# A change to a kernel

A Trainium2 kernel in raw Bass. Each change is traced through the code before it is run; then its result is given, and at the end why.

## The inputs

From the reference program:

~~~python
D_MODEL = 1024
BATCH = 1
SEQ = 512
DEPTH = 1
CHUNK = 64
HEAD_DIM = 64
D_A = 384
HEADS_A = D_A // HEAD_DIM
D_B = 256
HEADS_B = D_B // HEAD_DIM
D_C = 384
HEADS_C = D_C // HEAD_DIM
D_MIX = D_A + D_B + D_C
IN_COLS = 2 * D_A + 3 * D_B + 2 * D_C
CONV_A_WIDTH = 31
CONV_B_WIDTH = 3
SG_BLOCK = 128
PEER_HEADS = 8
D_KEY = 256
N_KEYS = 128
N_EXPERTS = N_KEYS * N_KEYS
TOPK = 16
PEER_BLOCK = 128
PLE_DIM = 256
EPS = 1e-6
D_MIX_2 = D_MODEL
SB_HEADS = 8
SB_HEAD_DIM = 64
SB_WIDTH = SB_HEADS * SB_HEAD_DIM
POOL_WINDOWS = (2, 4, 8, 16)
POOL_GROUPS = len(POOL_WINDOWS)
POOL_WIDTH = D_MIX_2 - SB_WIDTH
POOL_GROUP_DIM = POOL_WIDTH // POOL_GROUPS
IN_PROJ_COLS = 3 * SB_WIDTH + POOL_WIDTH
Q_BLOCK = 128
N_MEM = 256
MEM_HEADS = 4
MEM_HEAD_DIM = D_MODEL // MEM_HEADS
N_EXPERTS_2 = 32
TOP_K = 4
D_FF = D_MODEL
SWIGLU_LIMIT = 7.0
SWIGLU_ALPHA = 1.702
MOE_BLOCK = 128
RMS_EPS = 1e-5
_drawn_inputs = setup_inputs
def setup_inputs(seed=0):
    out = dict(first_inputs(seed))
    for name, value in second_inputs(seed + 1).items():
        if name != "x":
            out[name + "_2"] = value
    return out
def setup_inputs(seed=0):
    import zlib
    import numpy as np
    out = dict(_drawn_inputs(seed))
    spreads = {}
    factors = {'ln_c_b': 2.682,
     'g_mem_q_2': 2.695,
     'b_expert_in_2': 8.0,
     'b_expert_out_2': 8.0,
     'ln_a_b': 2.706,
     'g_ple': 2.695,
     'g_ffn': 3.083}
    for name, (base, spread) in spreads.items():
        noise = np.random.default_rng([zlib.crc32(name.encode()), seed]).standard_normal(out[name].shape)
        drawn = base * np.exp(spread * noise) if base else spread * noise
        out[name] = jnp.asarray(drawn.astype(out[name].dtype))
    for name, factor in factors.items():
        out[name] = (out[name] * factor).astype(out[name].dtype)
    return out
~~~

## The kernel

This version passes the check below. Parts that the changes do not touch are left out, as marked.

~~~python
from contextlib import ExitStack
from itertools import chain
import numpy as np
import concourse.bass as bass
from concourse import mybir
ALU = mybir.AluOpType
ACT = mybir.ActivationFunctionType
F32 = mybir.dt.float32
BF16 = mybir.dt.bfloat16
F16 = mybir.dt.float16
I32 = mybir.dt.int32
U32 = mybir.dt.uint32
AX = mybir.AxisListType.X
P = 128
S = 512
# ... lines 16 to 18 left out
NC = 512
# ... lines 20 to 55 left out
for _name, _w in (("ident", P), ("lt", P), ("gt", P), ("ones", P), ("bones", P), ("wsmask", P),
# ... lines 57 to 68 left out
def constants():
# ... lines 70 to 77 left out
    put("gt", p > m)
    put("ones", 1.0)
# ... lines 80 to 92 left out
        self.at = {label: start + i + 1 for i, label in enumerate(self.labels)}
# ... lines 94 to 97 left out
def build(nc, t, out):
    ctx = ExitStack()
    with ctx:
# ... lines 101 to 115 left out
        bank = ctx.enter_context(nc.psum_tensor("banks", [P, 8, NC], F32))
        def const(name, lo=0, hi=None):
            o, w = _C[name]
            return cst[:, o + lo:o + (w if hi is None else hi)]
# ... lines 120 to 122 left out
        ident = const("ident")
# ... lines 124 to 136 left out
        at = {"pe": 0, "dve": 0, "act": 0, "pool": 0, "late": 0, "row": 0}
# ... lines 138 to 141 left out
        def cols(w, lo, n=NC, k=KD):
# ... lines 143 to 160 left out
        class Projection:
# ... lines 162 to 192 left out
            def square(self, eng, i):
# ... lines 194 to 196 left out
                nc.scalar.activation(stat[:, 8 + i:9 + i], stat[:, i:i + 1], ACT.Sqrt, scale=1.0 / D,
                                     bias=const("eps", self.eps_col, self.eps_col + 1)).then_inc(act_done, 1)
            def add(self, eng, i, n):
                eng.wait_ge(pe_done, self.pe["p", i, n])
                hv = h[:, i, n * NC:(n + 1) * NC]
# ... lines 202 to 214 left out
        def region(lo, n):
            return X[:, lo:lo + n]
# ... lines 217 to 235 left out
        assert o <= 4 * KD * NC
# ... lines 237 to 242 left out
        dvl = []
# ... lines 244 to 249 left out
        with nc.Block() as block:
# ... lines 251 to 260 left out
            def _(eng):
                for i in range(NT):
# ... lines 263 to 267 left out
                    nc.scalar.activation(stat[:, 4 + i:5 + i], stat[:, i:i + 1], ACT.Sqrt, scale=1.0 / D,
                                         bias=const("eps", 0, 1)).then_inc(act_done, 1)
# ... lines 270 to 341 left out
        def mixer_scalar(eng):
            for j, (_, _, c, tt) in enumerate(jobs):
# ... lines 344 to 353 left out
                if j == VJ + 2:
                    eng.wait_ge(dve_done, dv["vvar"])
                    nc.scalar.activation(s24, s24, ACT.Sqrt, scale=1.0 / HD, bias=const("eps", 0, 1))\
# ... lines 357 to 360 left out
            nc.scalar.activation(zT[:, VAL:VAL + TA, FIRST], bank[:, 3, 0:TA * P].rearrange("p (c m) -> p c m", c=TA), ACT.Sqrt,
                                 bias=const("eps", 0, 1)).then_inc(act_done, 1)
# ... lines 363 to 370 left out
            for c in range(TA):
                eng.wait_ge(pe_done, pe["av", 1, c])
                nc.scalar.activation(zT[:, VAL + c, OTHERS], bank[:, 4 + c, 0:S - P], ACT.Sqrt,
                                     bias=const("eps", 0, 1)).then_inc(act_done, 1)
# ... lines 375 to 453 left out
        def mixer_tensor(eng):
# ... lines 455 to 468 left out
            def mix(i):
                for tt in range(NT):
                    for half in range(2):
                        hd = 2 * i + half
                        mm = nc.tensor.matmul(bank[half * HD:(half + 1) * HD, i, tt * P:(tt + 1) * P],
# ... lines 474 to 477 left out
            for c in range(TA):
                eng.wait_ge(dve_done, dv["tap", WA - 1, c])
                mm = nc.tensor.matmul(bank[:, 4 + c, :], const("bones"), acc[:, c, :], start=True, stop=True)
# ... lines 481 to 486 left out
            for c in range(TA):
                mm = nc.tensor.matmul(bank[:, 3, c * P:(c + 1) * P], const("bones"), zT[:, GATE + c, FIRST], start=True, stop=True)
# ... lines 489 to 492 left out
            for c in range(TA):
                nc.tensor.matmul(bank[:, 4 + c, 0:S - P], const("bones"), zT[:, GATE + c, OTHERS], start=True, stop=True).then_inc(pe_done, 1)
        def mixer_gpsimd(eng):
            eng.wait_ge(late_in, mixer_at)
            eng.tensor_tensor(wsT[:, :, :], wsT[:, :, :],
                              const("wsmask").rearrange("p (o i) -> p o i", o=1).to_broadcast([P, HC, P]),
# ... lines 499 to 555 left out
        iota16 = const("iota", 0, TOPK).rearrange("p (o i) -> p o i", o=1).to_broadcast([P, 2 * TOPK, TOPK])
# ... lines 557 to 573 left out
        def spread_at(tt, half, hd, g):
            first = tt * GK + half * HT + IN_HALF.index((g, 4 * hd))
# ... lines 576 to 587 left out
        HEAD = [("half", i, j) for j in range(NBEST) for i in range(2)] + ["kf", "cand"] + [("best", j) for j in range(NBEST)]
# ... lines 589 to 599 left out
        TOP = {}
# ... lines 601 to 676 left out
        po = steps("pool", ["hi", "r1", "mid", "r2", "lo", "midc"])
# ... lines 678 to 683 left out
        def split_biases(eng):
# ... lines 685 to 689 left out
            eng.wait_ge(pool_done, po["r1"])
# ... lines 691 to 728 left out
        W = 2 * P
# ... lines 730 to 732 left out
        LAST = PASSES - 1
# ... lines 734 to 774 left out
        outT = [low, high[:, :, 0:P], high[:, :, P:W]]
        rows1 = [of_k(region(0, 2 * D), 2), of_k(region(0, D), 1), of_k(words[:, 3 * D:4 * D], 1)]
        rows2 = [rows1[0], of_k(region(4096, D), 1), rows1[2]]
        gates2 = [of_k(words[:, 2 * D:4 * D], 2), of_k(region(D, D), 1), of_k(words[:, 2 * D:3 * D], 1)]
        pT = [of_k(extra[:, 2 * D:2 * D + 2 * w], 2) for w in WS]
        wpool = of_k(extra[:, 2 * D:2 * D + 2 * W], 4)
        Ks = [of_k(region(10240, 4 * W), 4), of_k(region(13632, 4 * P), 4), of_k(region(14336, 4 * P), 4)]
        Vs = [of_k(region(2048, 2 * NC), 2), of_k(region(12032, NC), 1), of_k(region(14848, NC), 1)]
        q2 = [of_k(region(3072, 4 * w), 4) for w in WS]
        LU = [w + PADU for w in WS]
        uT = [of_k(region(12544, 4 * n), 4) for n in LU]
        kmT = of_k(region(8192, KD * NMEM), KD)
        vm = of_k(extra[:, 0:2 * D], TM)
        memT = high
        prob = [region(o, len(x) * MH * NMEM).rearrange("p (t h m) -> p t h m", t=len(x), h=MH) for o, x in zip((4096, 0, 5120), TILES)]
        mem_row = [low[:, 4 * i:4 * i + 4, :] for i in range(TM)]
        OFFS = [[0, W], [0, P, 2 * P], [0, P, 2 * P, 3 * P]]
        WIDTH = [[W, P], [P, P, P], [P, P, P, P]]
        ZW = [3 * P, 3 * P, 4 * P]
        NG = SBH // 2
        KEY_TILE = [(0, 0), (0, 1), (1, 0), (2, 0)]
        zs = [[region(0, 2 * ZW[0])]] * LAST + [[wring[1][:, i * D:(i + 1) * D] for i in range(2)]]
        sp_ = [[region(768, 2 * ZW[0])]] * LAST + [[wring[1][:, (2 + i) * D:(3 + i) * D] for i in range(2)]]
        wt = [[region(11264, 2 * ZW[0])]] * LAST + [[region(i * D, D) for i in range(2)]]
        pooled = [of_k(region(4096, 4 * w), 4) for w in WS]
        pl = [[region(o + i * n, n) for i in range(2)] for o, n in zip((5120, 5120, 4608), LU)]
        def flat(x):
            return x.rearrange("p (h c) -> p h c", h=2)
# ... lines 803 to 812 stand in the diff
        def value_part(i):
            x, j = KEY_TILE[i]
            return Vs[x][:, j, :]
# ... lines 816 to 821 stand in the diff
                return const("lt").rearrange("p (a o n) -> p a o n", a=1, o=1).to_broadcast([P, 2, 2, P])
            return const("lt").rearrange("p (o n) -> p o n", o=1).to_broadcast([P, 2, P])
        sqs = [[q2[s][:, k, :] for k in range(4)] + [pooled[s][:, g, :] for g in range(4)] for s in range(PASSES)]
        dev = [[zs[s][0][:, WS[s]:2 * WS[s]], zs[s][0][:, 0:WS[s]]] for s in range(PASSES)]
        NORMS = ["n1", "f", "n2", "n3", "n4"]
        def norm_col(name, s):
            return 0 if name == "nm" else 6 + 6 * NORMS.index(name) if s == 0 else 36 + 15 * (s - 1) + 3 * NORMS.index(name)
        mx, nmx, rs, ri = ([stat[:, 96 + 8 * i:104 + 8 * i]] + [stat[:, 66 + 4 * i:70 + 4 * i]] * LAST for i in range(4))
        POOL_AT = 1
        pel, acl, dvl, pol = [], [], [], []
        def tiles_of(s):
            return range(len(TILES[s]))
        def squared_labels(name, s):
            return [(name + "q", s, i) for i in tiles_of(s)] + [(name + "d", s)]
        def scaled_labels(name, s):
            return [(name + "r", s)] + [(name + "s", s, i) for i in tiles_of(s)]
        def turned_labels(name, s):
            return [(name, s, i, hf) for i in tiles_of(s) for hf in range(2)]
        def unit_labels(name, ss, us=range(4)):
            return [(name, s, u) for u in us for s in ss]
        def norm_labels(name, s, turned=True):
            acl.extend(squared_labels(name, s))
            dvl.extend(scaled_labels(name, s))
            if turned:
                pel.extend(turned_labels(name, s))
                dvl.extend(turned_labels(name + "o", s))
        def score_labels(s):
            n = 2 * len(TILES[s])
# ... lines 850 to 856 left out
        for s in range(PASSES):
# ... lines 858 to 869 left out
                    sc, xp, mxl, pr = score_labels(s2)
                    pel += sc
                    acl += xp
                    dvl += mxl
                for s2 in TOGETHER:
                    dvl += score_labels(s2)[3]
            norm_labels("n1", s)
            pel += [("pg", s, u) for u in range(4)]
            pel += [("e", s, i, n) for i in tiles_of(s) for n in range(2)]
            acl += [("pg", s, u) for u in range(4)]
            dvl += [x for i in tiles_of(s) for x in (("em", s, i, 0), ("em", s, i, 1), ("ha", s, i))]
            norm_labels("f", s, False)
            if s == LAST:
                pel += [(kind, s2, k) for kind, s2 in (("pt", 0), ("pt", 1), ("ov", 0)) for k in range(MH)]
                acl += [("pt", s2, k) for s2 in TOGETHER for k in (1, 3)]
                dvl += [("pt", s2, k) for s2 in TOGETHER for k in (0, 2)]
            acl += squared_labels("n2", s)
            dvl += scaled_labels("n2", s)
            if s == LAST:
                acl += [("ov", 0, 1), ("ov", 0, 3)]
                dvl += [("ov", 0, 0), ("ov", 0, 2)]
            pel += turned_labels("n2", s)
            dvl += turned_labels("n2o", s)
            pel += [("in2", s, u) for u in range(BEFORE_Z[s])] + [("z", s, 0)] + [("in2", s, u) for u in range(BEFORE_Z[s], 8)]
            acl += [("in2", s, u) for u in range(BEFORE_SOFT[s])] + [("ab", s, 0), ("ex", s, 0), ("ln", s, 0)]
            acl += [("in2", s, u) for u in range(BEFORE_SOFT[s], 8)]
            dvl += [("zc", s, 0)]
            if s == LAST:
# ... lines 898 to 904 stand in the diff
                here, nxt, g = it < NG, it + 1 < NG, it - POOL_AT
                if s < LAST:
                    pel += [("a", s, it)] + ([("z", s, it + 1)] if nxt else []) + [("pool", s, it), ("o", s, it)]
                    acl += ([("sq", s, it - 1)] if it else []) + [("w", s, it)]
                    acl += [("ab", s, it + 1), ("ex", s, it + 1), ("ln", s, it + 1)] if nxt else []
                    acl += [("po", s, it), ("sq", s, 4 + it)]
                    dvl += [("t1", s, it), ("t2", s, it)] + ([("zc", s, it + 1)] if nxt else []) + [("wm", s, it)]
                    dvl += ([("sp", s, it + 1), ("mk", s, it + 1)] if nxt else []) + [("oc", s, it)]
                else:
                    pel += ([("z", s, it + 1)] if nxt else []) + FILL.get(it, []) + ([("a", s, it)] if here else []) + ([("o", s, it - 1)] if it else [])
                    pel += ([("pool", s, g)] if 0 <= g < 4 else []) + (["psum"] if it == NG else [])
                    acl += [("sq", s, it - 2)] if it >= 2 else []
# ... lines 917 to 923 stand in the diff
            dvl += [("prec", s)] + [("sn", s, k) for k in range(4, 8)] + [("srec", s)] + [("sn", s, k) for k in range(4)]
        s = LAST
        pel += unit_labels("o2", [s]) + unit_labels("mo", TOGETHER, [2]) + turned_labels("n3", s) + unit_labels("mq", [s])
        acl += squared_labels("n3", s) + unit_labels("mq", [s])
        dvl += unit_labels("o2", [s]) + scaled_labels("n3", s) + unit_labels("mo", TOGETHER, [2]) + turned_labels("n3o", s)
        sc, xp, mxl, pr = score_labels(s)
        pel += sc + unit_labels("mo", TOGETHER, [3]) + [(kind, s, k) for kind in ("pt", "ov") for k in range(MH)]
        acl += xp + [(kind, s, k) for kind in ("pt", "ov") for k in (1, 3)]
        dvl += mxl + pr + unit_labels("mo", TOGETHER, [3]) + [(kind, s, k) for kind in ("pt", "ov") for k in (0, 2)]
        pel += unit_labels("mo", [s], range(2)) + [x for s2 in TOGETHER for x in turned_labels("n4", s2)]
        pel += unit_labels("mo", [s], range(2, 4)) + turned_labels("n4", s)
        for s2 in range(PASSES):
            acl += squared_labels("n4", s2)
        dvl += [x for s2 in TOGETHER for x in scaled_labels("n4", s2)] + unit_labels("mo", [s], range(2))
        dvl += [x for s2 in TOGETHER for x in turned_labels("n4o", s2)] + unit_labels("mo", [s], range(2, 4))
        dvl += scaled_labels("n4", s) + turned_labels("n4o", s)
        for s in range(PASSES):
            pol += [("pad", s)] + [x for g in range(4) for x in [("win", s, g, i) for i in range(g + 1)] + [("mean", s, g), ("edge", s, g), ("less", s, g)]]
        mid_at = {"pe": Steps(0, pel), "act": Steps(0, acl), "dve": Steps(0, dvl), "pool": Steps(0, pol)}
        mid_pe, mid_act, mid_dve, mid_pool = sem("mid_pe"), sem("mid_act"), sem("mid_dve"), sem("mid_pool")
        mid_sem = {"pe": mid_pe, "act": mid_act, "dve": mid_dve, "pool": mid_pool}
        emitted = {"pe": 0, "act": 0, "dve": 0, "pool": 0}
        def when(e, label):
            return mid_sem[e], mid_at[e][label]
        def did(e, label):
            emitted[e] += 1
            assert mid_at[e][label] == emitted[e], (e, label)
            return 1
        DURING_RING, AFTER_RING, ASIDE_RING = [2, 3, 4, 5, 6, 7], list(range(8)), [0, 1]
        owner, turn, placed_in = {}, {}, {}
        rotation = {}
        def claim(use, b, parts, emptied):
# ... lines 956 to 959 left out
            placed_in[use] = b
        WHOLE = [(0, r) for r in range(2)]
        TWO = [(i, r) for i in range(2) for r in range(2)]
        for use in pel:
            name, s = use[0], use[1]
            if name in ("z", "a"):
                emptied = ("dve", ("zc" if name == "z" else "t2", s, use[2]))
# ... lines 967 to 1019 left out
        for tt in range(NT):
            searched[tt] = TOP["head", tt, PH - 1]["half", 1, NBEST - 1]
# ... lines 1022 to 1028 left out
        def mid_square(eng, name, s, src, junk, ready, eps_col):
# ... lines 1030 to 1037 left out
            nc.scalar.activation(stat[:, c + n:c + 2 * n], stat[:, c:c + n], ACT.Sqrt, scale=1.0 / D, bias=const("eps", eps_col, eps_col + 1))\
              .then_inc(mid_act, did("act", (name + "d", s)))
        def mid_scale(eng, name, s, src, dst, by_row):
# ... lines 1041 to 1043 left out
            nc.vector.reciprocal(stat[:, c + 2 * n:c + 3 * n], stat[:, c + n:c + 2 * n]).then_inc(mid_dve, did("dve", (name + "r", s)))
            eng.wait_ge(*when("dve", (name + "r", s)))
            for i in range(n):
# ... lines 1047 to 1051 left out
                ins.then_inc(mid_dve, did("dve", (name + "s", s, i)))
        def mid_turned(eng, name, s, gain, dst):
            for i in tiles_of(s):
                yield due_of(name, s) + 2 + LAG[s]
                for hf in range(2):
                    eng.wait_ge(*when("pe", (name, s, i, hf)))
                    b4 = of_k(bank[:, placed_in[name, s, i, hf], :], 4)
# ... lines 1059 to 1063 left out
                    ins.then_inc(mid_dve, did("dve", (name + "o", s, i, hf)))
        def begin(eng, use):
            for e, label in turn[use]:
                eng.wait_ge(*when(e, label))
            return placed_in[use]
        def mid_turn(eng, name, s, part):
            for i in tiles_of(s):
                yield due_of(name, s) + 1 + LAG[s]
                eng.wait_ge(*when("dve", (name + "s", s, i)))
                for hf in range(2):
                    b = begin(eng, (name, s, i, hf))
                    for k in range(4):
                        mm = nc.tensor.transpose(bank[:, b, k * P:(k + 1) * P], part(i, 4 * hf + k), ident)
                    mm.then_inc(mid_pe, did("pe", (name, s, i, hf)))
        def product(eng, name, s, u, src, by_token, ready):
# ... lines 1079 to 1081 left out
            for j in range(len(TILES[s]) if by_token else 2):
                if j == 0 or len(TILES[s]) > 1:
                    yield unit_due(name, s, u, j)
                if j == 0:
# ... lines 1086 to 1088 left out
                    b = begin(eng, use)
# ... lines 1090 to 1096 left out
            mm.then_inc(mid_pe, did("pe", use))
        def by_rows(use):
            n = len(TILES[use[1]])
            return of_k(bank[:, placed_in[use], 0:n * W], n)
        def by_columns(use):
            return of_k(bank[:, placed_in[use], 0:2 * WS[use[1]]], 2)
# ... lines 1103 to 1167 left out
        def mid_gpsimd(eng, s):
# ... lines 1169 to 1182 left out
            for g, win in enumerate(WINS):
# ... lines 1184 to 1202 left out
                if s == 0:
                    eng.tensor_tensor(dst[:, 0:PADU], src[:, PADU:2 * PADU], const("rcount", g * PADU, (g + 1) * PADU), ALU.mult)\
# ... lines 1205 to 1242 left out
        def early_pe(eng, s, mo=None):
# ... lines 1244 to 1246 left out
            for i in tiles_of(s):
                yield due_of("e", s)
                if i == 0:
                    eng.wait_ge(pT_in, 16 * (s + 1))
                    eng.wait_ge(unit_in[unit_at["pe", s, 0][0]], unit_at["pe", s, 0][1])
                for n in range(2):
                    b = begin(eng, ("e", s, i, n))
                    for k in range(2):
                        mm = nc.tensor.matmul(bank[:, b, :], pT[s][:, k, i * P:(i + 1) * P],
                                              unit_words(("pe", s, 0))[:, k * D + n * NC:k * D + (n + 1) * NC], start=k == 0, stop=k == 1)
                    mm.then_inc(mid_pe, did("pe", ("e", s, i, n)))
            if s == LAST:
                for s2 in TOGETHER:
                    yield from turned_prob_pe(eng, s2)
                yield from values_pe(eng, 0)
            yield from mid_turn(eng, "n2", s, row_part(rows1[s]))
            def z_of(g):
                b = begin(eng, ("z", s, g))
                for i in range(len(WIDTH[s])):
                    for at_, hd in enumerate((2 * g, 2 * g + 1)):
                        r = hd % 2 * HD
                        mm = nc.tensor.matmul(bank_part(s, b, at_, i), key_part(i)[r:r + HD, hd // 2, :],
                                              q2[s][r:r + HD, hd // 2, WS[s] - WIDTH[s][i]:WS[s]], start=True, stop=True)
                mm.then_inc(mid_pe, did("pe", ("z", s, g)))
            for u in range(8):
                if u == BEFORE_Z[s]:
                    yield due_of("at", s)
                    eng.wait_ge(*when("act", ("in2", s, 3)))
# ... lines 1275 to 1280 stand in the diff
                for at_ in range(2):
                    for i in range(n):
                        for j in range(i, n):
                            dst = bank_part(s, b, at_, i)[:, WIDTH[s][i] - WIDTH[s][j]:]
                            mm = nc.tensor.matmul(dst, const("gt") if j == i else const("ones"), seg(s, sp_[s][g % len(sp_[s])], at_, j),
                                                  start=j == i, stop=j == n - 1, skip_group_check=True)
                mm.then_inc(mid_pe, did("pe", ("a", s, g)))
            def result_of(g):
                eng.wait_ge(*when("dve", ("wm", s, g)))
                b = begin(eng, ("o", s, g))
                n = len(WIDTH[s])
                for i in range(n):
                    for at_, hd in enumerate((2 * g, 2 * g + 1)):
                        r = hd % 2 * HD
                        lo = WS[s] - WIDTH[s][i]
                        mm = nc.tensor.matmul(bank[r:r + HD, b, lo:lo + WIDTH[s][i]], value_part(i)[:, hd * HD:(hd + 1) * HD],
                                              seg(s, wt[s][g % len(wt[s])], at_, i), start=i == 0, stop=i == n - 1, skip_group_check=True)
                mm.then_inc(mid_pe, did("pe", ("o", s, g)))
            def pooled_by(g):
                if g == 0:
                    eng.wait_ge(wpool_in, 16 * (s + 1))
                eng.wait_ge(*when("pool", ("less", s, g)))
                b = begin(eng, ("pool", s, g))
                nc.tensor.matmul(bank[:, b, 0:WS[s]], wpool[:, g, :], pooled[s][:, g, :], start=True, stop=True)\
                  .then_inc(mid_pe, did("pe", ("pool", s, g)))
            def squares(name, ks):
                for k in ks:
                    eng.wait_ge(*when("act", ("sq", s, k)))
                    if k % 4 == 0:
                        b = begin(eng, (name, s))
                    mm = nc.tensor.matmul(bank[:, b, 0:WS[s]], const("ones"), sqs[s][k], start=k % 4 == 0, stop=k % 4 == 3)
                mm.then_inc(mid_pe, did("pe", (name, s)))
# ... lines 1313 to 1350 left out
            for ks in (range(4, KD), range(4)):
# ... lines 1352 to 1354 left out
                for u in range(4):
                    unit = ("o2", s, u)
                    if ks[0]:
                        eng.wait_ge(unit_in[unit_at[unit][0]], unit_at[unit][1])
                        begin(eng, unit)
                    for k in ks:
                        mm = nc.tensor.matmul(bank[:, placed_in[unit], 0:W], xT_[s][:, k, :], unit_view(unit)[:, k, :],
                                              start=k == 4, stop=k == 3, skip_group_check=True)
                    if ks[0] == 0:
                        mm.then_inc(mid_pe, did("pe", unit))
        def scores_pe(eng, s):
            for j in range(2 * len(TILES[s])):
# ... lines 1367 to 1370 left out
                b = begin(eng, ("sc", s, j))
# ... lines 1372 to 1376 left out
                mm.then_inc(mid_pe, did("pe", ("sc", s, j)))
        def turned_prob_pe(eng, s):
            for hd in range(MH):
# ... lines 1380 to 1382 left out
                b = begin(eng, ("pt", s, hd))
# ... lines 1384 to 1387 left out
                mm.then_inc(mid_pe, did("pe", ("pt", s, hd)))
        def values_pe(eng, s):
            for c2 in range(MH):
                yield due_of("ma", s) + 6 + c2 // 2
                eng.wait_ge(*when("act" if c2 % 2 else "dve", ("pt", s, c2)))
                b = begin(eng, ("ov", s, c2))
# ... lines 1394 to 1398 left out
                mm.then_inc(mid_pe, did("pe", ("ov", s, c2)))
# ... lines 1400 to 1430 left out
        def early_act(eng, s):
# ... lines 1432 to 1448 left out
            def softplus(g):
                x = sp_[s][g % len(sp_[s])]
                eng.wait_ge(*when("dve", ("zc", s, g)))
                if g >= len(sp_[s]):
                    eng.wait_ge(*when("pe", ("a", s, g - len(sp_[s]))))
                nc.scalar.activation(x, zs[s][g % len(zs[s])], ACT.Abs).then_inc(mid_act, did("act", ("ab", s, g)))
# ... lines 1455 to 1457 left out
                nc.scalar.activation(x, x, ACT.Ln, bias=const("ones", 0, 1)).then_inc(mid_act, did("act", ("ln", s, g)))
# ... lines 1459 to 1483 left out
            def pool_out(g):
                use = ("pool", s, g)
                eng.wait_ge(*when("pe", use))
                nc.scalar.activation(xT_[s][:, 4 + g, :], bank[:, placed_in[use], 0:WS[s]], ACT.Copy,
# ... lines 1488 to 1519 left out
            for n, name in enumerate(("psum", "ssum")):
                eng.wait_ge(*when("pe", (name, s)))
                nc.scalar.activation(dev[s][n], bank[:, placed_in[name, s], 0:WS[s]], ACT.Sqrt, scale=1.0 / S,
                                     bias=const("eps", 1, 2)).then_inc(mid_act, did("act", (name[0] + "sd", s)))
# ... lines 1524 to 1526 left out
        def softmax_act(eng, s):
            for j in range(2 * len(TILES[s])):
                yield due_of("ma", s) + 2 + j // 2 + s
                eng.wait_ge(*when("dve", ("ng", s, j)))
                for e in range(2):
                    nc.scalar.activation(prob[s][:, j // 2, j % 2 * 2 + e, :], bank[:, placed_in["sc", s, j], e * NMEM:(e + 1) * NMEM], ACT.Exp,
                                         scale=SCALE, bias=nmx[s][:, 2 * j + e:2 * j + e + 1],
                                         accum_out=rs[s][:, 2 * j + e:2 * j + e + 1]).then_inc(mid_act, did("act", ("xp", s, j, e)))
        def copies_act(eng, kind, s):
            for k in (1, 3):
                yield due_of("ma", s) + (5 if kind == "pt" else 7) + k // 2
                eng.wait_ge(*when("pe", (kind, s, k)))
                dst = (nT if kind == "pt" else xT_)[s][:, 2 * k:2 * k + 2, :]
                nc.scalar.activation(dst, by_columns((kind, s, k)), ACT.Copy).then_inc(mid_act, did("act", (kind, s, k)))
# ... lines 1541 to 1549 left out
        def last_act(eng):
# ... lines 1551 to 1556 left out
            for kind in ("pt", "ov"):
                yield from copies_act(eng, kind, s)
            for s2 in range(PASSES):
                yield from mid_square(eng, "n4", s2, rows_of_h(s2), each_row(rows2[s2], s2), [[when("dve", ("mo", s2, 3))], []], 1)
        def add_unit(eng, s, use):
            eng.wait_ge(*when("pe", use))
            hv = h[:, TILES[s][0]:TILES[s][-1] + 1, use[2] * W:(use[2] + 1) * W]
            nc.vector.tensor_tensor(hv, hv, by_rows(use), ALU.add).then_inc(mid_dve, did("dve", use))
        def early_dve(eng, s):
            hs, rows_ = rows_of_h(s), each_row(rows1[s], s)
            yield from mid_scale(eng, "n1", s, hs, rows_, False)
            yield from mid_turned(eng, "n1", s, param("g_ple"), nT[s])
            for i in tiles_of(s):
                yield due_of("e", s) + 1
                for n in range(2):
                    eng.wait_ge(*when("pe", ("e", s, i, n)))
                    if i == 0 and n == 0:
                        eng.wait_ge(*when("act", ("pg", s, 3)))
                    g = gates2[s][:, i, n * NC:(n + 1) * NC]
                    nc.vector.scalar_tensor_tensor(out=g, in0=g, scalar=1.0, in1=bank[:, placed_in["e", s, i, n], :], op0=ALU.add,
                                                   op1=ALU.mult).then_inc(mid_dve, did("dve", ("em", s, i, n)))
                eng.wait_ge(*when("dve", ("em", s, i, 1)))
                nc.vector.scalar_tensor_tensor(out=hs[i], in0=gates2[s][:, i, :], scalar=0.5, in1=hs[i], op0=ALU.mult, op1=ALU.add)\
                  .then_inc(mid_dve, did("dve", ("ha", s, i)))
            yield due_of("f", s)
            eng.wait_ge(row_in, row_at + 16)
            yield from mid_scale(eng, "f", s, hs, hs, True)
            if s == LAST:
                for s2 in TOGETHER:
                    yield from copies_dve(eng, "pt", s2)
            yield from mid_scale(eng, "n2", s, hs, rows_, False)
            if s == LAST:
                yield from copies_dve(eng, "ov", 0)
            yield from mid_turned(eng, "n2", s, param("g_mix_2"), nT[s])
            def logits(g):
                eng.wait_ge(*when("pe", ("z", s, g)))
                if g >= len(zs[s]):
                    eng.wait_ge(*when("dve", ("t1", s, g - len(zs[s]))))
                nc.vector.tensor_copy(flat(zs[s][g % len(zs[s])]), flat_banks(s, placed_in["z", s, g])).then_inc(mid_dve, did("dve", ("zc", s, g)))
            def softplus(g):
                x = sp_[s][g % len(sp_[s])]
                eng.wait_ge(*when("act", ("ln", s, g)))
                eng.wait_ge(*when("dve", ("zc", s, g)))
                nc.vector.scalar_tensor_tensor(out=x, in0=zs[s][g % len(zs[s])], scalar=0.0, in1=x, op0=ALU.max, op1=ALU.add)\
# ... lines 1601 to 1606 stand in the diff
                if s == 0 and g == 0:
                    eng.wait_ge(gates_spread, 16 * len(weighed))
                if g >= len(wt[s]):
                    eng.wait_ge(*when("pe", ("o", s, g - len(wt[s]))))
                nc.vector.tensor_tensor(x, z, a, ALU.subtract).then_inc(mid_dve, did("dve", ("t1", s, g)))
                eng.wait_ge(*when("dve", ("t1", s, g)))
                eng.wait_ge(*when("pe", ("a", s, g)))
                nc.vector.tensor_tensor(flat(x), flat(x), flat_banks(s, placed_in["a", s, g]), ALU.subtract)\
                  .then_inc(mid_dve, did("dve", ("t2", s, g)))
            def masked(g):
                x = wt[s][g % len(wt[s])]
                eng.wait_ge(*when("act", ("w", s, g)))
                nc.vector.tensor_tensor(diagonals(s, x), diagonals(s, x), below(s), ALU.mult).then_inc(mid_dve, did("dve", ("wm", s, g)))
            def result(g):
                use = ("o", s, g)
                eng.wait_ge(*when("pe", use))
                nc.vector.tensor_copy(xT_[s][:, g, :], bank[:, placed_in[use], 0:WS[s]]).then_inc(mid_dve, did("dve", ("oc", s, g)))
            def normed(ks, name, d):
                eng.wait_ge(*when("act", (name[0] + "sd", s)))
                nc.vector.reciprocal(d, d).then_inc(mid_dve, did("dve", (name, s)))
                eng.wait_ge(*when("dve", (name, s)))
                for k in ks:
                    g = param("g_sb", k, k + 1) if k < 4 else param("g_pool", k - 4, k - 3)
                    nc.vector.scalar_tensor_tensor(out=xT_[s][:, k, :], in0=xT_[s][:, k, :], scalar=g, in1=d, op0=ALU.mult, op1=ALU.mult)\
                      .then_inc(mid_dve, did("dve", ("sn", s, k)))
            t0 = due_of("at", s)
            yield t0 + 2
            if s == 0:
# ... lines 1635 to 1669 left out
        def softmax_dve(eng, s):
            for j in range(2 * len(TILES[s])):
# ... lines 1672 to 1674 left out
                nc.vector.tensor_reduce(mx[s][:, 2 * j:2 * j + 2], of_k(bank[:, placed_in[use], :], 2), AX, ALU.max)\
                  .then_inc(mid_dve, did("dve", ("mx", s, j)))
                eng.wait_ge(*when("dve", ("mx", s, j)))
                nc.vector.tensor_scalar(nmx[s][:, 2 * j:2 * j + 2], mx[s][:, 2 * j:2 * j + 2], -SCALE, None, ALU.mult)\
                  .then_inc(mid_dve, did("dve", ("ng", s, j)))
        def shares_dve(eng, s):
# ... lines 1681 to 1683 left out
            nc.vector.reciprocal(ri[s], rs[s]).then_inc(mid_dve, did("dve", ("rec", s)))
            eng.wait_ge(*when("dve", ("rec", s)))
            for j in range(n):
                pr = prob[s][:, j // 2, j % 2 * 2:j % 2 * 2 + 2, :]
                nc.vector.tensor_tensor(pr, pr, over(ri[s][:, 2 * j:2 * j + 2], NMEM), ALU.mult).then_inc(mid_dve, did("dve", ("p", s, j)))
        def copies_dve(eng, kind, s):
            for k in (0, 2):
                yield due_of("ma", s) + (5 if kind == "pt" else 7) + k // 2
                eng.wait_ge(*when("pe", (kind, s, k)))
                dst = (nT if kind == "pt" else xT_)[s][:, 2 * k:2 * k + 2, :]
                nc.vector.tensor_copy(dst, by_columns((kind, s, k))).then_inc(mid_dve, did("dve", (kind, s, k)))
# ... lines 1695 to 1707 left out
        def last_dve(eng):
# ... lines 1709 to 1718 left out
            for kind in ("pt", "ov"):
                yield from copies_dve(eng, kind, s)
# ... lines 1721 to 1730 left out
        with nc.Block() as block:
# ... lines 1732 to 1773 left out
            def _(eng):
                def find(tt, hd):
                    at_ = TOP["head", tt, hd]
                    for j in range(NBEST):
                        for i in range(2):
                            g = 2 * hd + i
                            src = scores[:, row_of(tt), g, :]
                            if j:
                                eng.wait_ge(top, at_["half", i, j - 1])
# ... lines 1783 to 1786 left out
                    eng.wait_ge(top, at_["half", 1, NBEST - 1])
# ... lines 1788 to 1793 left out
                    for j in range(NBEST):
                        eng.wait_ge(top, at_["best", j - 1] if j else at_["cand"])
                        best_step(j, cand, cv, ci).then_inc(top, 1)
                        yield
                    eng.wait_ge(top, at_["best", NBEST - 1])
# ... lines 1799 to 1808 left out
                    eng.wait_ge(top, at_["and"])
                    nc.vector.tensor_copy(cf, cq).then_inc(top, 1)
                    yield
                    eng.wait_ge(top, at_["cf"])
                    nc.vector.tensor_tensor(hot3, over(cf, TOPK), iota16, ALU.is_equal).then_inc(top, 1)
                    yield
                    eng.wait_ge(top, at_["hot"])
# ... lines 1816 to 1818 left out
                    eng.wait_ge(top, at_["pick"])
                    nc.vector.tensor_reduce(ef, hot3, AX, ALU.add).then_inc(top, 1)
                    yield
                    eng.wait_ge(top, at_["ef"])
# ... lines 1823 to 1839 left out
                def weigh(tt, h0, h1):
                    at_ = TOP["gates", tt, h0, h1]
# ... lines 1842 to 1844 left out
                    eng.wait_ge(top, at_["sum"])
                    nc.vector.reciprocal(sm[:, PH + h0:PH + h1], sm[:, h0:h1]).then_inc(top, 1)
                    yield
                    eng.wait_ge(top, at_["rec"])
# ... lines 1849 to 1866 left out
                def add_tile(tt):
# ... lines 1868 to 1872 left out
                    else:
                        nc.vector.tensor_tensor(h[:, tt, 0:NC], h[:, tt, 0:NC], bank[:, b, :], ALU.add).then_inc(h_added, 1)
                        for lo in (0, HALF):
                            hv = h[lo:lo + HALF, tt, NC:D]
# ... lines 1877 to 1879 left out
                nc.vector.tensor_tensor(ident4, const("iota", 0, BLOCK), const("emod", 0, BLOCK), ALU.is_equal).then_inc(ident2_ok, 1)
# ... lines 1881 to 1926 left out
            def _(eng):
# ... lines 1928 to 1977 left out
                def spread_out():
                    heads, nth = 0, 0
                    for item in REST:
                        kind, tt, h0 = item[0:3]
                        if tt == 0:
                            continue
                        for two in range(2):
                            yield last_of[item] + two
                            if two == 0:
                                eng.wait_ge(top, TOP[item]["idx" if kind == "head" else "gate", 3])
                            for block in (2 * two, 2 * two + 1):
                                src = slice(block * BLOCK, (block + 1) * BLOCK)
                                at_, every = spread_at(tt, two, h0, block % 2)
                                for j in range(4):
                                    dst = slice(j * BLOCK, (j + 1) * BLOCK)
                                    if kind == "head":
                                        nc.scalar.activation(eidx[dst, at_:at_ + 3 * every + 1:every],
                                                             which[src, 4 * j:4 * j + 4], ACT.Copy).then_inc(index_spread, 1)
                                    else:
                                        nc.scalar.activation(gates[dst, at_:at_ + 7 * every + 1:every].rearrange("p (h i) -> p h i", h=2),
# ... lines 1998 to 2037 left out
            def _(eng):
# ... lines 2039 to 2101 left out
                for pair in range(NT * GK // PAIR):
# ... lines 2103 to 2107 left out
                    for half in range(2):
                        for g in range(PAIR):
                            if tt:
                                block, i = block_of(n + g)
                                lo, width = (2 * (k // HT) + block + 2 * half) % 4 * BLOCK, BLOCK
# ... lines 2113 to 2116 left out
                            mm = nc.tensor.matmul(bank[lo:lo + width, sum_bank[tt] + half, :], diag[:, (n + g) % NDIAG, 0:width],
                                                  places[place_of[n + g]][:, D + half * NC:D + (half + 1) * NC],
                                                  start=first, stop=last, skip_group_check=True)
                            if half:
# ... lines 2121 to 2188 left out
        gsb_ = [work[:, D + 3 * NC * i:D + 3 * NC * i + NC] for i in range(2)]
        usb = [work[:, D + 3 * NC * i + NC:D + 3 * NC * i + 2 * NC] for i in range(2)]
        act_ = [work[:, D + 3 * NC * i + 2 * NC:D + 3 * NC * i + 3 * NC] for i in range(2)]
# ... lines 2192 to 2194 left out
        PIECE = NC // 2
# ... lines 2196 to 2232 left out
        dvl = ["ones16", "lt16", "tok16", "lgT", "lg"] + [("mx", i) for i in range(NT)] + [("ix", i) for i in range(NT)] + ["tf", "tsub"]
# ... lines 2234 to 2256 left out
        with nc.Block() as block:
# ... lines 2258 to 2315 left out
            def _(eng):
                eng.wait_ge(late_in, r_at)
                for k in range(KD):
                    for tt in range(NT):
                        mm = nc.tensor.matmul(bank[tt * NE:(tt + 1) * NE, 0, 0:P], wr[:, k, :], aT[:, k, tt * P:(tt + 1) * P],
                                              start=k == 0, stop=k == KD - 1, skip_group_check=True)
# ... lines 2322 to 2356 left out
                def into(b_, r0, nrows, c, w):
                    for k in range(4):
                        for tile, lo, width in tiles(nrows):
                            mm = nc.tensor.matmul(bank[tile, b_, 0:width], xT[:, c % 2 * 4 + k, r0:r0 + nrows],
                                                  w[:, k * D + lo:k * D + lo + width], start=c % 2 == 0 and k == 0, stop=False,
                                                  skip_group_check=True)
                    return mm
                def out_of(i, nrows, c, w, ks=range(4)):
                    nj = 8 * nrows // P
                    hv = hT[i].rearrange("p (j m) -> p j m", j=4)
                    for k in ks:
                        kk = c % 2 * 4 + k
                        for tile, lo, width in tiles(nrows):
                            mm = nc.tensor.matmul(bank[tile, YB[i], 0:width], hv[:, kk % nj, kk // nj * nrows:(kk // nj + 1) * nrows],
                                                  w[:, k * D + lo:k * D + lo + width], start=kk == 0, stop=False, skip_group_check=True)
                    return mm
                def bias(b_, nrows, col, one_hot):
                    for tile, lo, width in tiles(nrows):
                        mm = nc.tensor.matmul(bank[tile, b_, 0:width], one_hot[:, 0:nrows], b3[:, col + lo:col + lo + width],
                                              start=False, stop=True, skip_group_check=True)
# ... lines 2377 to 2380 left out
                for s, p in enumerate(ORDER):
# ... lines 2382 to 2386 left out
                    for c in range(4):
# ... lines 2388 to 2391 left out
                        for i, (r0, nrows) in enumerate(parts[s]):
                            if c == 2 and i == 1:
                                after(eng, y_out[1], seconds[s])
                            mm = into(b_[i], r0, nrows, c, w[c])
# ... lines 2396 to 2467 left out
            def _(eng):
# ... lines 2469 to 2491 left out
                for s, p in enumerate(ORDER):
# ... lines 2493 to 2502 left out
                    for i, (r0, nrows) in enumerate(parts[s]):
                        store(i, nrows, nth[i], p * P + r0)
# ... lines 2505 to 2515 left out
            def _(eng):
# ... lines 2517 to 2528 left out
                V(nc.vector.tensor_copy(ones16, const("ones")))
                V(nc.vector.tensor_copy(lt16, const("lt")))
                V(nc.vector.tensor_copy(tok16, over(const("tok"), NE)))
# ... lines 2532 to 2546 left out
                for i in range(NT):
                    V(nc.vector.tensor_tensor(oh[:, i, :, :], over(tf[:, i, 0:EK], NE), over_t(const("iota", 0, NE)), ALU.is_equal))
# ... lines 2549 to 2559 left out
                V(nc.vector.tensor_tensor(firsthot, line(const("iota", 0, FIRST_ROWS), NT, FIRST_ROWS), over(first, FIRST_ROWS), ALU.is_equal))
                cnt = bank[:, 2, 0:NE]
                V(nc.vector.scalar_tensor_tensor(out=key, in0=cnt, scalar=float(NE), in1=const("rev"), op0=ALU.mult, op1=ALU.add))
# ... lines 2563 to 2570 left out
                V(nc.vector.tensor_tensor(grid, line(pos, NE, NE), over(const("iota", 0, NE), NE), ALU.is_equal))
                eng.wait_ge(dve_done, dv["eqp"])
                V(nc.vector.tensor_tensor(grid, grid, line(const("iota", 0, NE), NE, NE), ALU.mult))
# ... lines 2574 to 2602 left out
                V(nc.vector.tensor_tensor(rowhot, line(const("iota"), NPAIR, P), over(rowa, P), ALU.is_equal))
                V(nc.vector.tensor_tensor(poshot, line(const("iota", 0, NE), NPAIR, NE), over(psel, NE), ALU.is_equal))
                eng.wait_ge(dve_done, dv["poseq"])
                ph4 = poshot.rearrange("p (t k) b -> p t (k b)", t=NT)
                V(nc.vector.tensor_tensor(ph4, ph4, over(const("tok"), EK * NE), ALU.mult))
# ... lines 2608 to 2614 left out
                V(nc.vector.tensor_tensor(oge, over(spare, MAXO), line(const("iota", 0, MAXO), NE, MAXO), ALU.is_gt))
# ... lines 2616 to 2618 left out
                V(nc.vector.tensor_tensor_scan(out=bend2, data0=const("ones", 0, NE), data1=nb2, initial=0.0, op0=ALU.mult, op1=ALU.add))
# ... lines 2620 to 2630 left out
                V(nc.vector.tensor_tensor(qge, over(r64, MAXO - 1), line(const("iota", 1, MAXO), NPAIR, MAXO - 1), ALU.is_ge))
# ... lines 2632 to 2637 left out
                V(nc.vector.tensor_tensor(rowhot2, line(const("iota", 0, 64), NPAIR, 64), over(r2, 64), ALU.is_equal))
                eng.wait_ge(dve_done, dv["blk2s"])
                V(nc.vector.tensor_tensor(blkhot2, line(const("iota", 0, NBO), NPAIR, NBO), over(b2sel, NBO), ALU.is_equal))
                eng.wait_ge(dve_done, dv["blkeq"])
                bh4 = blkhot2.rearrange("p (t k) b -> p t (k b)", t=NT)
                V(nc.vector.tensor_tensor(bh4, bh4, over(const("tok"), EK * NBO), ALU.mult))
# ... lines 2644 to 2653 left out
                V(nc.vector.tensor_tensor(grid, line(bend2, NBO, NE), over(const("iota", 0, NBO), NE), ALU.is_le))
# ... lines 2655 to 2716 left out
        with nc.Block() as block:
# ... lines 2718 to 2748 left out
            def _(eng):
                for tt in range(NT):
# ... lines 2751 to 2754 left out
                    nc.scalar.activation(stat[:, 4 + tt:5 + tt], stat[:, tt:tt + 1], ACT.Sqrt, scale=1.0 / D,
                                         bias=const("eps", 1, 2)).then_inc(act_done, 1)
# ... lines 2757 to 2770 left out
def kernel(**inputs):
# ... lines 2772 to 2804 left out
    t = {n: nc.dram_tensor(f"in_{n}", a.shape, mybir.dt.from_np(a.dtype), kind="ExternalInput").ap()
         for n, a in arrays.items()}
    out = nc.dram_tensor("out_0", (1, S, D), F32, kind="ExternalOutput").ap()
# ... lines 2808 to 2810 left out
~~~

## The check

Each version is built for the chip and then run in the instruction-level simulator with its race detector on. The run must end, and the outputs must be finite and agree with the reference within bounds. A version can fail by a data race, a semaphore race, a deadlock, NaN or inf, wrong values, a read of memory that it has not written, or a refusal by the build. The simulator fills memory that was never written with NaN and refuses most reads of bytes that still belong to an earlier tile. The race detector takes semaphore waits and drains, with what follows from them, as order. Queue order serves between TensorE's matmuls and transposes, except in the row-tile case below; on another engine it does not order a compute instruction's write after an earlier compute instruction's read, whatever the distance. It also counts as data races, when nothing orders them, two engines on one PSUM bank and 32-partition quadrant, reads included; two matmuls from different row tiles of one tiling mode into one bank and quadrant; and two Pool instructions in which different Q7 cores both read or both write the same 16 partitions, the cores being counted from each operand's start partition. A wait on an engine's compute instruction covers its earlier compute instructions. Most reads of SBUF or PSUM bytes last written under another tensor's name are refused, padding included.

## Change 1, to the kernel above

~~~diff
--- before.py
+++ after.py
@@ -803,10 +803,14 @@
         def flat_banks(s, b):
             return bank[:, b:b + 2, 0:ZW[s]]
         def seg(s, x, at_, i):
-            o = at_ * ZW[s] + OFFS[s][i]
+            o = (2 * i + at_) * P if s == LAST else at_ * ZW[s] + OFFS[s][i]
             return x[:, o:o + WIDTH[s][i]]
         def bank_part(s, b, at_, i):
+            if s == LAST:
+                o = (2 * (i % 2) + at_) * P
+                return bank[:, b + i // 2, o:o + P]
             return bank[:, b + at_, OFFS[s][i]:OFFS[s][i] + WIDTH[s][i]]
+        later = [region(15360 + i * 4 * P, 4 * P) for i in range(2)]
         def key_part(i):
             x, j = KEY_TILE[i]
             return Ks[x][:, :, j * P:(j + 1) * P]
@@ -816,6 +820,8 @@
         def diagonals(s, x):
             if s == 0:
                 return flat(x).rearrange("p h (j n) -> p h j n", n=P)[:, :, 0:3:2, :]
+            if s == LAST:
+                return x[:, 6 * P:8 * P].rearrange("p (h n) -> p h n", h=2)
             return flat(x)[:, :, ZW[s] - P:ZW[s]]
         def below(s):
             if s == 0:
@@ -898,7 +904,7 @@
                 pel += [("ov", 1, k) for k in range(MH)] + [("mo", 0, 0)]
                 acl += [("ov", 1, 1), ("ov", 1, 3)]
                 dvl += [("ov", 1, 0), ("ov", 1, 2)]
-            dvl += [("sp", s, 0), ("mk", s, 0)]
+            dvl += [("sp", s, 0), ("mk", s, 0)] + ([("r1", s, 0), ("r0", s, 0)] if s == LAST else [])
             if s == LAST:
                 dvl += [("mo", 0, 0)]
             for it in range(NG + (s == LAST)):
@@ -917,7 +923,8 @@
                     acl += [("ab", s, it + 1), ("ex", s, it + 1), ("ln", s, it + 1)] if nxt else []
                     acl += ([("w", s, it)] if here else []) + ([("po", s, g), ("sq", s, 4 + g)] if 0 <= g < 4 else [])
                     dvl += ([("zc", s, it + 1)] if nxt else []) + ([("t1", s, it), ("t2", s, it)] if here else [])
-                    dvl += ([("sp", s, it + 1), ("mk", s, it + 1)] if nxt else []) + ([("wm", s, it)] if here else [])
+                    dvl += [(kind, s, it + 1) for kind in ("sp", "mk", "r1", "r0")] if nxt else []
+                    dvl += [("wm", s, it)] if here else []
                     dvl += ([("oc", s, it - 1)] if it else []) + FILL.get(it, [])
             pel = [("psum", s) if x == "psum" else x for x in pel] + ([("psum", s)] if s < LAST else []) + [("ssum", s)]
             acl += [("sq", s, 3), ("psd", s), ("ssd", s)]
@@ -1275,6 +1282,17 @@
                     z_of(0)
                 yield from product(eng, "in2", s, u, nT[s], u in (4, 5), [when("dve", ("n2o", s, len(TILES[s]) - 1, 1))] if u == 0 else [])
             def sums_of(g):
+                if s == LAST:
+                    eng.wait_ge(*when("dve", ("r0", s, g)))
+                    b = begin(eng, ("a", s, g))
+                    x = sp_[s][g % 2]
+                    for half in range(2):
+                        nc.tensor.matmul(bank[:, b + half, :], const("gt"), x[:, half * NC:(half + 1) * NC], start=True, stop=False,
+                                         skip_group_check=True)
+                    nc.tensor.matmul(bank[:, b, :], const("ones"), later[g % 2], start=False, stop=True, skip_group_check=True)
+                    nc.tensor.matmul(bank[:, b + 1, 0:2 * P], const("ones"), x[:, 6 * P:8 * P], start=False, stop=True,
+                                     skip_group_check=True).then_inc(mid_pe, did("pe", ("a", s, g)))
+                    return
                 eng.wait_ge(*when("dve", ("mk", s, g)))
                 b = begin(eng, ("a", s, g))
                 n = len(WIDTH[s])
@@ -1601,6 +1619,16 @@
                   .then_inc(mid_dve, did("dve", ("sp", s, g)))
                 eng.wait_ge(*when("dve", ("sp", s, g)))
                 nc.vector.tensor_tensor(diagonals(s, x), diagonals(s, x), below(s), ALU.mult).then_inc(mid_dve, did("dve", ("mk", s, g)))
+                if s == LAST:
+                    r = later[g % 2]
+                    if g >= 2:
+                        eng.wait_ge(*when("pe", ("a", s, g - 2)))
+                    eng.wait_ge(*when("dve", ("mk", s, g)))
+                    nc.vector.tensor_tensor(r[:, 2 * P:4 * P], x[:, 4 * P:6 * P], x[:, 6 * P:8 * P], ALU.add)\
+                      .then_inc(mid_dve, did("dve", ("r1", s, g)))
+                    eng.wait_ge(*when("dve", ("r1", s, g)))
+                    nc.vector.tensor_tensor(r[:, 0:2 * P], x[:, 2 * P:4 * P], r[:, 2 * P:4 * P], ALU.add)\
+                      .then_inc(mid_dve, did("dve", ("r0", s, g)))
             def exponents(g):
                 x, z, a = wt[s][g % len(wt[s])], zs[s][g % len(zs[s])], sp_[s][g % len(sp_[s])]
                 eng.wait_ge(*when("dve", ("mk", s, g)))
~~~

### Trace

1. The diff, hunk by hunk.
 - `seg`: for the last pass, the column becomes `(2 * i + at_) * P`; it touches `wt` of that pass.
 - `bank_part`: for the last pass, it returns bank `b + i // 2`, columns `(2 * (i % 2) + at_) * P` onward.
 - `later`: two new SBUF views, `region(15360, 512)` and `region(15872, 512)`.
 - `diagonals`: for the last pass, `x[:, 6 * P:8 * P]`.
 - Label lists: `("r1", s, g)` and `("r0", s, g)` are added to `dvl` after `mk`, for it=-1 (g=0) and for each next group.
 - `sums_of`: for the last pass, four wide matmuls replace the 20 narrow ones; it waits on `r0` instead of `mk`.
 - DVE `softplus`: two adds into `later`.

2. Numbers for the last pass. `KEY_TILE = [(0, 0), (0, 1), (1, 0), (2, 0)]` gives three passes, so LAST = 2. `OFFS[2]` is [0, 128, 256, 384], every width is 128, and `ZW[2]` is 512. The z, sp and wt buffers are D = 1024 wide. Segments run to (2*3+1)*128+128 = 1024, so they fit.

3. Does the copy out of PSUM keep the layout? `flat_banks` is `bank[:, b:b + 2, 0:512]` and `flat` splits 1024 into two halves of 512. Segment (i, at_) lies at column (2i+at_)*128, which is half i//2, offset (2(i%2)+at_)*128. `bank_part` gives exactly that bank and offset. For (3, 1): 896, half 1, offset 384, bank b+1. The data mapping is consistent.

4. Is the arithmetic of `a` the same? Formerly block i received gt·sp_i plus ones·sp_j for all j > i. Now `gt` covers all eight segments in two matmuls of 512 columns, each one bank. `r[:, 2P:4P]` is sp_2+sp_3, which block 1 needs; `r[:, 0:2P]` is sp_1+sp_2+sp_3, which block 0 needs. In bank b+1, columns 0:256 receive ones·sp_3 for block 2, and block 3 receives none. All sums match. `start=True` occurs once per bank and covers all 512 columns, so the accumulation flags are sound. These operands use all 128 rows, so no row tiles arise here.

5. Diagonal masks. In the last pass only key tile 3 meets its own queries, and it occupies 768:1024 as (at_, n). `x[:, 6 * P:8 * P]` viewed as [P, 2, P] agrees in shape with `below(s)`. Both `mk` and `wm` use it; right.

6. Ordering of `later`. At g=0, `r1` waits `mk` 0, `r0` waits `r1` 0, and PE waits `r0` 0. At g=2 the slot of g=0 is reused, after `eng.wait_ge(*when("pe", ("a", s, g - 2)))`. At g=3 the wait is on `a` 1. The `a` increment sits on the fourth matmul, and a wait on it covers the earlier ones, including the read of `later`. ACT rewrites `sp_` for g=2 after `a` 0, which itself waited for `r0` 0. That is closed.

7. Space and neighbours of `later`. It ends at 15360+1024 = 16384, the bound of `assert o <= 4 * KD * NC` (4*8*512). `Vs[2]` is `region(14848, NC)`, ending at 15360. `uT` starts at 12544; `Ks[2]` ends at 14848. No printed view of this stage enters 15360:16384. Use in lines left out cannot be seen. The adds write their bytes before the reads, and X keeps its one name.

8. Label order. `dvl` holds sp, mk, r1, r0 for g=0, then `("mo", 0, 0)`; emission in `softplus` is sp, mk, r1, r0. For later groups the order is sp, mk, r1, r0, then `wm`. This fits the `did` assertion as far as the printed calls show. PE's wait target depends on `r0` from DVE, whose inputs come from ACT and an older `a`, so no cycle is evident.

9. Who else calls `bank_part`? `z_of(g)` does: `nc.tensor.matmul(bank_part(s, b, at_, i), key_part(i)[r:r + HD, hd // 2, :], q2[s][r:r + HD, ...], start=True, stop=True)`, with `r = hd % 2 * HD`. For at_=0, hd is even and r=0: operands on partitions 0:64. For at_=1, r=64: operands on partitions 64:128. These are two row tiles of 64 rows. Are they still kept in different banks?

10. Formerly `bank_part` returned `bank[:, b + at_, ...]`: head 0 in bank b, head 1 in bank b+1, so each row tile had its own bank. Now, at g=0:
 - i=0, at_=0: row tile 0, bank b, columns 0:128, partitions 0:128.
 - i=0, at_=1: row tile 64, bank b, columns 128:256, partitions 0:128.
 - i=1: row tiles 0 and 64, bank b, columns 256:384 and 384:512.
 - i=2 and 3: the same alternation in bank b+1.
 Consecutive matmuls from different row tiles thus write the same bank in all four quadrants. Disjoint columns do not help, because the rule is by bank and quadrant.

11. Does anything order them? The loop has no wait between the eight matmuls; the only increment is on the last, `mm.then_inc(mid_pe, did("pe", ("z", s, g)))`. Queue order does not serve across row tiles. The Trainium skill's PSUM page says that different row tiles cannot access one bank at the same time and that software must synchronise them; two such writes into one bank and quadrant raise the collision error. The same holds for g=1, 2 and 3, and the first case is `z_of(0)` of the last pass.

12. Remaining uses: `result_of` writes `bank[r:r + HD, b, ...]` with 128-row operands, so its two heads are column tiles on different quadrants; that stays clean. The copies of `z` and `a` wait for their PE labels, so no cross-engine conflict arises from the new layout.

13. Weighing: sums, masks, labels and waits hold on the printed lines. The regrouping by block puts both heads' z products, from row tiles 0 and 64, into one PSUM bank with nothing between them. That is certain on every schedule and comes before the new sums are ever read. The forecast is a data race reported as a PSUM bank conflict between TensorE matmuls in `z_of` of the last pass.

Verdict before the run: it fails with a data race (chance of passing: 4 in 100).

### Result

The version failed with a data race.

~~~text
PsumBankConflict: PSUM bank conflict (core 0): PE WRITE(banks) and the earlier PE WRITE(banks) both use PSUM bank 2, partitions 0-31, and nothing orders them: the earlier instruction is PE instruction #2850 and engine PE is only synchronized with PE instructions through #2849. PSUM collision: two Tensor Engine matmuls from different row tiles (stationary operands at SBUF partitions 0 and 64, tiling mode 64x128) write the same PSUM bank quadrant (partitions 0-127 and 0-127) without ordering. The PE array runs different row tiles of one tiling mode concurrently; on trn2 this is NRT error 1004 (PSUM_COLLISION) at 4 or more fp32 columns per matmul and silently wrong sums at 1-2 columns.
Prior Instruction I-14015 :  PE Matmult wait:S[mid_act]>=153 out=[dt.float32@banks_set+1024:[[4096, 128], [1, 128]]] in=[dt.float32@arena_set+23552:[[36864, 64], [1, 128]], dt.float32@arena_set+30720:[[36864, 64], [1, 128]]] start_tensor_calc=True stop_tensor_calc=True tile_size=(64, 128) tile_position=(0, 0) 
Current Instruction I-14016 :  PE Matmult out=[dt.float32@banks_set+1152:[[4096, 128], [1, 128]]] in=[dt.float32@arena_set+2382848:[[36864, 64], [1, 128]], dt.float32@arena_set+2390016:[[36864, 64], [1, 128]]] start_tensor_calc=True stop_tensor_calc=True tile_size=(64, 128) tile_position=(64, 0) 
~~~

## Trying a fix

Steps 9 to 11 found this fault. I-14015 and I-14016, at `banks_set+1024` and `+1152`, are the i=0 pair of `z_of(0)`: bank 2, row tiles 0 and 64. The z products need a bank per head; regrouping can happen in their copy.

~~~diff
--- before.py
+++ after.py
@@ -807,7 +807,4 @@
             return x[:, o:o + WIDTH[s][i]]
         def bank_part(s, b, at_, i):
-            if s == LAST:
-                o = (2 * (i % 2) + at_) * P
-                return bank[:, b + i // 2, o:o + P]
             return bank[:, b + at_, OFFS[s][i]:OFFS[s][i] + WIDTH[s][i]]
         later = [region(15360 + i * 4 * P, 4 * P) for i in range(2)]
@@ -1611,5 +1608,10 @@
                 if g >= len(zs[s]):
                     eng.wait_ge(*when("dve", ("t1", s, g - len(zs[s]))))
-                nc.vector.tensor_copy(flat(zs[s][g % len(zs[s])]), flat_banks(s, placed_in["z", s, g])).then_inc(mid_dve, did("dve", ("zc", s, g)))
+                z = zs[s][g % len(zs[s])]
+                dst, src = flat(z), flat_banks(s, placed_in["z", s, g])
+                if s == LAST:
+                    dst = z.rearrange("p (i h n) -> p h i n", h=2, n=P)
+                    src = src.rearrange("p h (i n) -> p h i n", n=P)
+                nc.vector.tensor_copy(dst, src).then_inc(mid_dve, did("dve", ("zc", s, g)))
             def softplus(g):
                 x = sp_[s][g % len(sp_[s])]
~~~

Each row tile of `z_of` keeps its own bank again. The copy sends head h, block i to column (2i+h)*128, as `seg` expects, and the `a` sums stay grouped by block for `t2`. No label or wait changes. The risks are the permuted view in the copy, with three free dimensions, and left-out code that uses `later`'s columns 15360 to 16384 or still expects the old segment layout. These seem small. Chance of passing: 86 in 100.

The patched version passed the check.

The pass confirms the cause: with the `bank_part` branch gone, the two row tiles of `z_of` write separate banks and the collision is cured, though the patched version was not run on a chip. The wide sums, `later`, `r1` and `r0` stay; only the regrouping of the z products in PSUM is given up, done now in the `zc` copy. No wait is added. Neither hunk was tested alone. The forecast for the patch had left open the permuted view in the copy and what left-out lines might use; the check found no fault in either.

## Why change 1 failed

The deciding rule, in the Trainium skill's PSUM page and in the message, is that different row tiles may not access one bank and quadrant at once. Before the change `bank[:, b + at_, ...]` protected these lines, with one bank per row tile. With 128 columns each, a chip would be harmed: error 1004 (not run).

The trace in hindsight. The forecast was right, and steps 9 to 11 decided it. Step 1 says the labels are added "for it=-1 (g=0)"; the loop is `for it in range(NG + (s == LAST))`, which begins at 0, and the g=0 labels are appended before it. Step 7 rested partly on left-out lines, since `PADU` and other users of 15360:16384 are not printed. The patched version keeps `later`, `r1`, `r0` and the wide matmuls, so their sums, masks and label order pass in the simulator.

To carry over. When a helper that chooses PSUM banks is changed for one caller, list its other callers and check whether matmuls from different row tiles (here, operands at partitions 0 and 64) now share a bank and quadrant with nothing that orders them. A regrouping of heads can be done in the copy out of PSUM, with each row tile left its own bank.
